# A change to a kernel

A Trainium2 kernel in raw Bass. Each change is traced through the code before it is run; then its result is given, and at the end why.

## The inputs

From the reference program:

~~~python
D_MODEL = 2048
BATCH = 1
SEQ = 256
DEPTH = 2
N_MEM = 256
HEAD_DIM = 128
N_MEM_HEADS = 4
MEM_W = N_MEM_HEADS * HEAD_DIM
MIX_W = D_MODEL - MEM_W
DN_HEADS = MIX_W // HEAD_DIM
DN_CHUNK = 64
CONV_W = 5
GM_GROUPS = MIX_W // HEAD_DIM
GM_CHUNK = 128
FFN_HIDDEN = 4 * D_MODEL
N_MIXERS = 2
N_DN_LAYERS = (DEPTH + 1) // 2
N_GM_LAYERS = DEPTH // 2
DN_IN = 4 * MIX_W + 4 * DN_HEADS + MEM_W
GM_IN = 2 * MIX_W + MEM_W
RMS_EPS = 1e-6
L2_EPS = 1e-6
kernel_name = "bidir_hybrid_deltanet_gmlp_memxattn"
_drawn_inputs = setup_inputs
def setup_inputs(seed: int = 0) -> dict:
    key = jax.random.key(seed)
    ks = jax.random.split(key, 24)
    f32 = jnp.float32
    nrm = lambda k, shape, scale: jax.random.normal(k, shape, f32) * scale
    gain = lambda k, shape: 1.0 + 0.05 * jax.random.normal(k, shape, f32)
    dt = jnp.exp(jax.random.uniform(ks[5], (N_DN_LAYERS, 2, DN_HEADS), f32)
                 * (np.log(0.1) - np.log(0.001)) + np.log(0.001))
    return {
        "x": nrm(ks[0], (BATCH, SEQ, D_MODEL), 1.0),
        "mem": nrm(ks[1], (BATCH, N_MEM, D_MODEL), 1.0),
        "mem_norm_g": gain(ks[2], (D_MODEL,)),
        "tok_norm_g": gain(ks[3], (DEPTH, D_MODEL)),
        "dn_w_in": nrm(ks[4], (N_DN_LAYERS, D_MODEL, DN_IN), D_MODEL ** -0.5),
        "dn_conv_w": nrm(ks[6], (N_DN_LAYERS, CONV_W, 3 * MIX_W), CONV_W ** -0.5),
        "dn_a_log": jnp.log(jax.random.uniform(ks[7], (N_DN_LAYERS, 2, DN_HEADS), f32, 1.0, 16.0)),
        "dn_dt_bias": dt + jnp.log(-jnp.expm1(-dt)),
        "dn_out_norm_g": gain(ks[8], (N_DN_LAYERS, HEAD_DIM)),
        "gm_w_in": nrm(ks[9], (N_GM_LAYERS, D_MODEL, GM_IN), D_MODEL ** -0.5),
        "gm_v_norm_g": gain(ks[10], (N_GM_LAYERS, MIX_W)),
        "gm_w_s": nrm(ks[11], (N_GM_LAYERS, GM_GROUPS, GM_CHUNK, GM_CHUNK), 0.5 * GM_CHUNK ** -0.5),
        "gm_b_s": gain(ks[12], (N_GM_LAYERS, GM_GROUPS, GM_CHUNK)),
        "mem_w_kv": nrm(ks[13], (DEPTH, D_MODEL, 2 * MEM_W), D_MODEL ** -0.5),
        "tok_w_out": nrm(ks[14], (DEPTH, MIX_W + MEM_W, D_MODEL), (MIX_W + MEM_W) ** -0.5),
        "ffn_norm_g": gain(ks[15], (DEPTH, D_MODEL)),
        "ffn_w1": nrm(ks[16], (DEPTH, D_MODEL, FFN_HIDDEN), D_MODEL ** -0.5),
        "ffn_w2": nrm(ks[17], (DEPTH, FFN_HIDDEN, D_MODEL), FFN_HIDDEN ** -0.5),
        "final_norm_g": gain(ks[18], (D_MODEL,)),
    }
def setup_inputs(seed=0):
    import zlib
    import numpy as np
    out = dict(_drawn_inputs(seed))
    spreads = {}
    factors = {'mem_norm_g': 8.0, 'gm_v_norm_g': 21.964, 'gm_b_s': 11.13, 'dn_out_norm_g': 3.748}
    for name, (base, spread) in spreads.items():
        noise = np.random.default_rng([zlib.crc32(name.encode()), seed]).standard_normal(out[name].shape)
        drawn = base * np.exp(spread * noise) if base else spread * noise
        out[name] = __import__('jax').numpy.asarray(drawn.astype(out[name].dtype))
    for name, factor in factors.items():
        out[name] = (out[name] * factor).astype(out[name].dtype)
    return out
~~~

## The kernel

This version passes the check below. Parts that the changes do not touch are left out, as marked.

~~~python
from contextlib import ExitStack
from itertools import chain
import numpy as np
import concourse.bass as bass
from concourse import mybir
F32 = mybir.dt.float32
F32R = mybir.dt.float32r
ACT = mybir.ActivationFunctionType
ALU = mybir.AluOpType
AX = mybir.AxisListType
P = 128
D = 2048
SEQ = 256
HD = 128
NH = 12
MIX = NH * HD
CONV = 5
HID = 8192
# ... lines 19 to 32 stand in the diff
    i = np.arange(P)
    upper = i[:, None] <= i[None, :]
    c = np.zeros((P, C_ALL), np.float32)
    c[:, C_ID:C_ID + P] = np.eye(P)
    c[:, C_UP:C_UP + P] = upper
    c[:, C_LO:C_LO + P] = upper.T
    c[:, C_BIGF:C_BIGF + P] = np.where(upper, 0.0, BIG)
    c[:, C_BIGB:C_BIGB + P] = np.where(upper.T, 0.0, BIG)
    first = (i[:, None] % 2 == 1) & (i[None, :] == i[:, None] - 1)
    c[:, C_M1L:C_M1L + P] = -first.astype(np.float32)
    c[:, C_M1T:C_M1T + P] = -first.T.astype(np.float32)
    c[:, C_ONE:C_ONE + P] = 1.0
    j = np.arange(HALF)
# ... lines 46 to 51 stand in the diff
R_FFN = (25, 60)
R_GM = 49
B_QM, B_DN, B_GM = 4, 5, 53
B_OUT = (17, 60)
B_FFN = (21, 64)
# ... lines 57 to 66 stand in the diff
A_DN2 = A_MIX0 + 4
A_MIX0B = A_DN2 + DN_AUX
A_FN0 = A_MIX0B + 2
A_FFN0 = A_FN0 + 8
A_TN1 = A_FFN0 + 32
A_WS = A_TN1 + 8
A_SG = A_WS + 3
A_ATT1 = A_SG + 6
A_MIX1 = A_ATT1 + 12
A_FN1 = A_MIX1 + 6
A_FFN1 = A_FN1 + 8
A_FFN = (A_FFN0, A_FFN1)
assert DN_AUX % 4 == 0
# ... lines 80 to 86 stand in the diff
N_SMALL = 93
def level_aux(l, direction, what):
    return DI + 6 * l + 2 * (l > 1) + {"Y": 0, "XT": 2, "XY": 4}[what] + direction
def encoder_trunk(nc, x, mem, consts, mem_norm_g, tok_norm_g, dn_w_in, dn_conv_w, dn_a_log, dn_dt_bias,
                  dn_out_norm_g, gm_w_in, gm_v_norm_g, gm_w_s, gm_b_s, mem_w_kv, tok_w_out, ffn_norm_g,
                  ffn_w1, ffn_w2, final_norm_g, out):
    ctx = ExitStack()
    sem_of = {}
    def sem(name):
        if name not in sem_of:
            sem_of[name] = ctx.enter_context(nc.semaphore(name))
        return sem_of[name]
    def sb(stack, name, shape, dt=F32):
        return stack.enter_context(nc.sbuf_tensor(name, shape, dt))
    with ctx:
        cst = sb(ctx, "cst", [P, C_ALL])
        dn = ExitStack()
        r1 = sb(dn, "r1", [P, 6192])
        tok = sb(dn, "tok", [P, 3, 2, NB])
        kqT = sb(dn, "kqT", [P, 2, 4, SEQ])
        Y = sb(dn, "Y", [P, 2, 8, P])
        attnT = sb(dn, "attnT", [P, 2, 2, 4, P])
        state_out = sb(dn, "state_out", [P, 2, 2, NB])
        pairY = sb(dn, "pairY", [P, 2, 4, P])
        gall = sb(dn, "gall", [P, 2 * G_ROWS, NH])
# ... lines 112 to 117 stand in the diff
        rs = sb(dn, "rs", [P, 3, 2, 4])
        before = ExitStack()
        wg_both = sb(before, "wg_both", [P, KT, 96], F32R)
        wg_hi, wg_lo = wg_both[:, :, 0:48], wg_both[:, :, 48:96]
        gate_T = sb(before, "gate_T", [P, SEQ])
        before.close()
        projections = sb(dn, "projections", [P, 3 * 2 * NB + 16])
        dn.close()
# ... lines 126 to 140 left out
        stage = sb(ctx, "stage", [P, STAGE])
        w_hi = sb(ctx, "w_hi", [P, SLOTS, NB], F32R)
# ... lines 143 to 162 left out
        zeros = sb(ctx, "zeros", [P, HALF])
        banks = [ctx.enter_context(nc.psum_tensor(f"pair{i}", [P, NB], F32)) for i in range(4)]
        aux = [ctx.enter_context(nc.psum_tensor(f"aux{i}", [P, NB], F32)) for i in range(4)]
# ... lines 166 to 168 left out
        ktok = Y[:].rearrange("p d (m h) i -> p d m (h i)", m=2)
# ... lines 170 to 176 left out
        NT = r1[:, 0:2048].rearrange("p (d m h i) -> p d m h i", d=2, m=2, h=4)
        XL = r1[:, 2048:4096].rearrange("p (d m h i) -> p d m h i", d=2, m=2, h=4)
        XoddT = r1[:, 4096:5120].rearrange("p (d c i) -> p d c i", d=2, c=4)
        XT0 = r1[:, 5120:6144].rearrange("p (m h i) -> p m h i", m=2, h=4)
        Xodd = r1[:, 5120:6144].rearrange("p (d x j) -> p d x j", d=2, x=8)
        Wmat = [XT0, XL[:, 1]]
# ... lines 183 to 190 stand in the diff
        kdec = [by_head(tok[:, 1, d]) for d in range(2)]
        v_tok = [by_head(tok[:, 2, m]) for m in range(2)]
        mem_tok = r1[:, 0:4096].rearrange("p (m d) -> p m d", m=2)
        junk_early = [attnT[:].rearrange("p a b h i -> p (a b h i)"), state_out[:].rearrange("p a b n -> p (a b n)")]
        early = dict(q=r1[:, 4096:5120].rearrange("p (m c) -> p m c", m=2),
                     qT=r1[:, 5120:6144].rearrange("p (h t) -> p h t", h=4),
# ... lines 197 to 202 left out
        ident = cst[:, C_ID:C_ID + P]
        ones = cst[:, C_ONE:C_ONE + P]
# ... lines 205 to 219 left out
        def drained(e, n, rounds=0):
            e.wait_ge(aux_drained[n % 4], rounds + (n // 4 + 2))
# ... lines 222 to 250 left out
        def _(sp):
# ... lines 252 to 277 left out
            sp.dma_start(cst[:, 0:P], consts[:, 0:P]).then_inc(sem("identity_loaded"), 16)
# ... lines 279 to 287 left out
            for half in range(2):
                cols = slice(half * (D // 2), (half + 1) * (D // 2))
# ... lines 290 to 301 left out
            sp.dma_start(cst[:, P:], consts[:, P:]).then_inc(sem("consts_loaded"), 16)
# ... lines 303 to 323 left out
            sp.dma_start(vgain[:], gm_v_norm_g[0:1].broadcast_to([P, MIX])).then_inc(sem("vgain_loaded"), 16)
# ... lines 325 to 329 left out
            sp.dma_start(final_gain, final_norm_g.rearrange("(a d) -> a d", a=1)
                         .broadcast_to([P, D])).then_inc(sem("final_gain_loaded"), 16)
# ... lines 332 to 339 left out
        def _(pe):
# ... lines 341 to 356 left out
            def proj_block(B, R, parity, fill=None, between=None):
                for s in range(SLABS):
                    if fill is not None:
                        drained(pe, fill[s])
# ... lines 361 to 363 left out
            def transposes(n, pieces, rounds=0):
                may_fill(pe, n, rounds)
                for col, src in pieces:
                    w = src.shape[0]
                    t = pe.transpose(aux[n % 4][0:src.shape[1], col:col + w], src, cst[0:w, C_ID:C_ID + w])
                t.then_inc(aux_filled[n % 4], 1)
# ... lines 370 to 372 left out
            def block_steps(B, R, fill=None):
                for s in range(SLABS):
                    if fill is not None:
                        drained(pe, fill[s])
# ... lines 377 to 412 left out
            def gates():
# ... lines 414 to 420 left out
                drained(pe, n)
# ... lines 422 to 426 left out
                pe.wait_ge(sem("consts_loaded"), 16)
                pe.wait_ge(sem("gate_steps"), 9)
                b = aux[n % 4]
                for m in range(2):
                    row = 2 * (G_G + m)
                    for d, c in ((0, C_UP), (1, C_LO)):
                        pe.matmul(b[:, m * 24 + d * 12:m * 24 + d * 12 + 12], cst[:, c:c + P],
                                  gall[:, row + d, :], start=True, stop=True)
                    mm = pe.matmul(b[:, 48 + m * 24:72 + m * 24], ones, gall[:, row:row + 2, :], start=True, stop=True)
                mm.then_inc(aux_filled[n % 4], 1)
                yield
            def attention(layer, n0, R):
# ... lines 439 to 444 left out
                for m in range(2):
                    for hp in range(2):
                        n = n0 + 2 + 2 * m + hp
                        drained(pe, n0 + hp)
# ... lines 449 to 460 left out
                for hp in range(2):
                    n = n0 + 10 + hp
                    drained(pe, n0 + 6 + 2 * hp)
                    drained(pe, n0 + 7 + 2 * hp)
# ... lines 465 to 472 left out
            def deltanet(g, base, rnd):
                bank = lambda n: aux[(base + n) % 4]
                fill = lambda n: may_fill(pe, base + n, rnd)
                have = lambda n: drained(pe, base + n, rnd)
                done = lambda mm, n: mm.then_inc(aux_filled[(base + n) % 4], 1)
                def product(n, lhs, rhs, width, mats, part=slice(0, P)):
                    fill(n)
                    for i in range(mats):
                        mm = pe.matmul(bank(n)[part, i * width:(i + 1) * width], lhs(i), rhs(i), start=True, stop=True)
                    done(mm, n)
                def by_tokens(X, n0):
                    pe.wait_ge(sem("silu_done"), g * 3 + (X + 1))
                    for m in range(2):
                        transposes(base + n0 + m,
                                   [(k * P, conv[X][:, k, m * P:(m + 1) * P]) for k in range(4)], rnd)
                for X in range(3):
                    for m in range(2):
                        pe.wait_ge(result_drained[m], g * 4 + (R_DN + X + 4))
# ... lines 491 to 496 stand in the diff
                yield
                by_tokens(1, DD + 2)
                yield
                yield
                for X in range(2):
                    for m in range(2):
                        have(DD + 2 * X + m)
                    for hp in range(2):
                        pair_transposes(base + DE + 2 * X + hp, tok[:, X], hp, rnd)
# ... lines 506 to 513 stand in the diff
                    have(DE + n)
                for m in range(2):
                    for hp in range(2):
                        n = DG + 2 * m + hp
                        fill(n)
                        for k in range(2):
                            hh = 2 * hp + k
                            mm = pe.matmul(bank(n)[:, k * 256:(k + 1) * 256], kqT[:, 1, hh, m * P:(m + 1) * P],
                                           kqT[:, 0:2, hh, m * P:(m + 1) * P], start=True, stop=True)
                        done(mm, n)
                yield
                yield
                for d in range(2):
                    for m in range(2):
# ... lines 528 to 533 stand in the diff
                    even = lambda c, d: XL[:, d, c // 2, 2 * (c % 2):2 * (c % 2) + 2, :].rearrange(
                        "p h (b two s) -> p h b two s", two=2, s=s)[:, :, :, 0, :]
                    for d in range(2):
                        pe.wait_ge(sem("odd_rows_ready"), g * 2 * len(LEVELS) + (2 * l + d + 1))
                        if l == 0:
                            if d == 0:
# ... lines 540 to 542 left out
                        else:
                            have(level_aux(l - 1, d, "XY"))
                        product(level_aux(l, d, "Y"), lambda c: two_of(NTodd, d, c), lambda c: even(c, d), P, 4)
                    for d in range(2):
                        pe.wait_ge(sem("odd_columns_ready"), g * 2 * len(LEVELS) + (2 * l + d + 1))
                        transposes(base + level_aux(l, d, "XT"),
                                   [(c * P, two_of(Xodd, d, c)) for c in range(4)], rnd)
                    yield
                    for d in range(2):
                        have(level_aux(l, d, "Y"))
                        have(level_aux(l, d, "XT"))
                        product(level_aux(l, d, "XY"), lambda c: XoddT[:, d, c, :], lambda c: pairY[:, d, c, :], P, 4)
                    if l == 1:
# ... lines 556 to 571 stand in the diff
                                lambda i: v_tok[d][:, 2 * hp + i, :], P, 2)
                yield
                for d in range(2):
                    have(DWV + 2 * d)
                    have(DWV + 2 * d + 1)
# ... lines 577 to 581 left out
                for X, n in ((1, DKS), (0, DQS)):
                    for d in range(2):
                        if X == 1:
                            have(DST + d)
                        product(n + d, lambda i: kqT[:, X, i, (1 - d) * P:(2 - d) * P], lambda i: S[:, d, i, :], P, 4)
                yield
                for d in range(2):
                    have(DKS + d)
                    product(DWR + d, lambda i: Wmat[d][:, 1 - d, i, :], lambda i: v_tok[1 - d][:, i, :], P, 4)
                yield
                for d in range(2):
                    have(DWR + d)
# ... lines 594 to 606 left out
            def projection_part(part, t, R):
                for n in range(4):
                    for j, p in enumerate(part):
                        if p < 6:
                            drained(pe, mix_fill[0][p])
                        else:
                            pe.wait_ge(sem("attention_split"), 1)
                        slab(t // 8, t % 8, R + n, (R + n) % 2, 2 * p, xT_hi, xT_lo, j == 0, j == len(part) - 1)
# ... lines 615 to 619 left out
            beside(deltanet(2, A_DN2, 0), projection_part(PART_A, 8 * B_OUT[0], R_OUT[0]), ALONE)
# ... lines 621 to 630 left out
            def ffn(layer, next_steps, next_fill=None):
                for half in range(2):
# ... lines 633 to 642 left out
                    def down(i, c, between):
                        for s in range(16):
                            if s == 4 and between is not None:
                                between()
                            drained(pe, A_FFN[layer] + s, half * 4)
# ... lines 648 to 659 left out
            def mixing():
# ... lines 661 to 665 left out
                for q in range(3):
                    drained(pe, A_WS + q)
# ... lines 668 to 685 left out
            def out_block(n):
                for s in range(SLABS):
                    if s < 6:
                        drained(pe, mix_fill[1][s])
# ... lines 690 to 705 left out
        def _(act):
            def split(B, s):
                for kt in (2 * s, 2 * s + 1):
                    slot = kt % SLOTS
                    act.wait_ge(landed[slot], B * 32 + 16 * (kt // SLOTS + 1))
                    act.activation(w_hi[:, slot], raw[:, slot], ACT.Copy).then_inc(hi_ready, 1)
# ... lines 712 to 733 left out
            def operand_hi(n, p, gain):
                filled(act, n)
                if gain is None:
                    act.activation(xT_hi[:, 2 * p:2 * p + 2, :], pair(n), ACT.Copy).then_inc(sem("xT_hi_ready"), 2)
# ... lines 738 to 757 left out
            drained(act, A_SMALL)
# ... lines 759 to 777 left out
            act.activation(wg_hi[:], wg, ACT.Copy).then_inc(sem("gate_hi"), 1)
# ... lines 779 to 827 left out
            def deltanet(g, base, rnd):
                fil = lambda n: filled(act, base + n, rnd)
                bank = lambda n: aux[(base + n) % 4]
                halves = lambda n: bank(n)[:].rearrange("p (k t) -> p k t", k=2)
                free = lambda ins, n: freed(ins, base + n)
# ... lines 833 to 835 left out
                def squares(X):
                    for m in range(2):
                        n = DD + 2 * X + m
                        fil(n)
                        act.activation(sq[:, 2 * X + m], bank(n)[:].rearrange("p (h i) -> p h i", h=4), ACT.Square
                                       ).then_inc(sem("head_squares"), 1)
                for X in range(3):
                    if X == 2:
                        fil(DA + 5)
                    for n in (2 * X, 2 * X + 1):
                        fil(DA + n)
                        c = 2 * (n % 2)
                        for k in range(2):
                            w = conv_w[:, bass.ds(g * 4 + (CONV // 2 * 36 + X * 12 + c + k), 1)]
                            act.activation(conv[X][:, c + k], halves(DA + n)[:, k], ACT.Copy, scale=w
                                           ).then_inc(sem("centre_tap"), 1)
                        free(act.activation(xpad[X][:, c:c + 2, 2:2 + SEQ], halves(DA + n), ACT.Copy), DA + n)
# ... lines 853 to 863 left out
                for X in range(2):
                    for hp in range(2):
                        n = DE + 2 * X + hp
                        fil(n)
                        free(act.activation(kqT[:, X, 2 * hp:2 * hp + 2, :], halves(n), ACT.Copy), n)
                yield
                for f in range(4):
                    drained(act, base + DF + f, rnd)
                    act.activation(NT[:, f // 2, f % 2], NT[:, f // 2, f % 2], ACT.Exp).then_inc(sem("decay_ready"), 1)
# ... lines 873 to 875 left out
                def odd_rows(s):
                    for d in range(2):
                        act.activation(NTodd[:, d].rearrange("p x (b s) -> p x b s", s=s),
                                       NT[:, d].rearrange("p m h (b two s) -> p (m h) b two s", two=2, s=s)[:, :, :, 1, :],
                                       ACT.Copy).then_inc(sem("odd_rows_ready"), 1)
                for m in range(2):
                    n = DH + 2 + m
# ... lines 883 to 893 stand in the diff
                        if l > 0:
                            drained(act, base + level_aux(l - 1, d, "XY"), rnd)
                        elif d == 0:
                            act.wait_ge(sem("x0_vector"), g * 2 + 2)
                        else:
                            act.wait_ge(sem("x0_pool"), g * 4 + 4)
                        act.activation(Xodd[:, d].rearrange("p x (b s) -> p x b s", s=s),
                                       XL[:, d].rearrange("p m h (b two s) -> p (m h) b two s", two=2, s=s)[:, :, :, 1, :],
                                       ACT.Copy).then_inc(sem("odd_columns_ready"), 1)
                    for d in range(2):
                        n = level_aux(l, d, "XT")
                        fil(n)
                        free(act.activation(XoddT[:, d].rearrange("p c i -> p (c i)"), bank(n)[:], ACT.Copy), n)
                    if l + 1 < len(LEVELS):
                        odd_rows(LEVELS[l + 1])
                    if l == 1:
                        silu(2)
                    yield
                    if l == 1:
                        for m in range(2):
# ... lines 914 to 925 stand in the diff
                    fil(DST + d)
                    free(act.activation(S[:, d], by_head(bank(DST + d)[:]), ACT.Copy), DST + d)
                yield
                yield
                yield
                for d in range(2):
                    drained(act, base + DO2 + d, rnd)
                for m in range(2):
                    act.activation(sq[:, m], by_head(o[:, m]), ACT.Square).then_inc(sem("out_squares"), 1)
# ... lines 935 to 960 left out
            act.activation(xT_hi[:, 12:16, :], moT[0], ACT.Copy).then_inc(sem("xT_hi_ready"), 4)
            beside(deltanet(2, A_DN2, 0), out_part(8 * B_OUT[0], 24), ALONE)
# ... lines 963 to 969 left out
            def hidden(layer, half, it, j):
                for q in range(2):
                    n = A_FFN[layer] + 2 * j + q
                    filled(act, n, half * 4 + it)
                    act.activation(hid_hi[:, bass.ds(it * 8 + (4 * j + 2 * q), 2), :], pair(n), ACT.Copy
# ... lines 975 to 1037 left out
            def out_split():
# ... lines 1039 to 1043 left out
                act.activation(xT_hi[:, 12:16, :], moT[1], ACT.Copy).then_inc(sem("xT_hi_ready"), 4)
# ... lines 1045 to 1060 left out
            for half in range(2):
                t = xn_late[:, 0, half * (D // 2):(half + 1) * (D // 2)]
                act.activation(t, t, ACT.Copy, scale=rstd[:, 0, 0:1]).then_inc(sem("output_ready0"), 1)
        @block.vector
        def _(dve):
# ... lines 1066 to 1094 left out
            def sum_squares(src, junk, m, k=0):
                dve.tensor_tensor_reduce(out=junk, in0=src, in1=src, scale=1.0, scalar=0.0, op0=ALU.mult,
                                         op1=ALU.add, accum_out=stat[:, k, m:m + 1]).then_inc(sem(f"squares_summed{m}"), 1)
# ... lines 1098 to 1113 left out
            def over(v, n):
                return v.unsqueeze(1).broadcast_to([P, n, v.shape[1]])
# ... lines 1116 to 1124 left out
            drained(dve, A_SMALL)
# ... lines 1126 to 1140 left out
            dve.tensor_tensor(wg_lo[:], wg, wg_hi[:].bitcast(F32), ALU.subtract).then_inc(sem("gate_weights_split"), 1)
# ... lines 1142 to 1147 left out
            def gates():
# ... lines 1149 to 1153 left out
                freed(dve.tensor_tensor(gate_T[0:96, :], gate_T[0:96, :], aux[n % 4][0:96, SEQ:], ALU.add), n)
# ... lines 1155 to 1158 left out
                for m in range(2):
                    dve.tensor_scalar(gt[:, m], aux[n % 4][:, m * 96:m * 96 + 48], rstd[:, 0, m:m + 1], None, ALU.mult
                                      ).then_inc(sem("gate_scaled"), 1)
                dve.wait_ge(sem("gate_scaled"), 2)
                for m in range(2):
                    e = dve.scalar_tensor_tensor(out=gt[:, m], in0=aux[n % 4][:, m * 96 + 48:m * 96 + 96],
                                                 scalar=rstd[:, 0, m:m + 1], in1=gt[:, m], op0=ALU.mult, op1=ALU.add)
# ... lines 1166 to 1168 left out
                drained(dve, n)
                dve.wait_ge(sem("gate_rows_loaded"), 32)
                dve.tensor_tensor(gtmp[:, 0], gt[:, :, 0:24], over(rows24[:, 1], 2), ALU.add).then_inc(steps, 1)
                dve.wait_ge(steps, 1)
                dve.tensor_scalar(gtmp[:, 1], gtmp[:, 0], -1.0, None, ALU.mult).then_inc(steps, 1)
# ... lines 1174 to 1179 left out
                dve.tensor_tensor(gtmp[:, 0], gtmp[:, 0], gtmp[:, 4], ALU.add).then_inc(steps, 1)
                dve.wait_ge(steps, 5)
                dve.tensor_tensor(gtmp[:, 0], gtmp[:, 0], over(rows24[:, 0], 2), ALU.mult).then_inc(steps, 1)
                dve.wait_ge(steps, 6)
                gm = lambda a: gall[:, 2 * a:2 * a + 4, :].rearrange("p (m d) h -> p m (d h)", m=2)
                dve.tensor_scalar(gm(G_G), gtmp[:, 0], -1.0, None, ALU.mult).then_inc(steps, 1)
                dve.tensor_scalar(gtmp[:, 3], gtmp[:, 3], 1.0, None, ALU.add).then_inc(steps, 1)
# ... lines 1187 to 1192 left out
                drained(dve, n)
                dve.tensor_copy(gm(G_GC), gx[:, 0:48].rearrange("p (m c) -> p m c", m=2)).then_inc(steps, 1)
                dve.tensor_tensor(gtmp[:, 0].rearrange("p m c -> p (m c)"), gx[:, 48:96], gx[:, 0:48], ALU.subtract
# ... lines 1196 to 1198 left out
                dve.tensor_scalar(gm(G_NEG), gm(G_EGC), -1.0, None, ALU.mult).then_inc(steps, 1)
                yield
            def attention(layer, n0):
                prob = buffers[layer]["prob"]
                yield
                for j in range(4):
# ... lines 1205 to 1209 left out
                    dve.tensor_scalar(nmax[:, 2 * j:2 * j + 2], amax[:, 2 * j:2 * j + 2], -(HD ** -0.5), None, ALU.mult
# ... lines 1211 to 1213 left out
                for j in range(4):
                    drained(dve, n0 + 2 + j)
                dve.reciprocal(arec[:], asum[:]).then_inc(sem("sum_inverse"), 1)
                dve.wait_ge(sem("sum_inverse"), layer + 1)
                for j in range(4):
                    t = prob[:, j // 2, 2 * (j % 2):2 * (j % 2) + 2, :]
                    dve.tensor_tensor(t, t, arec[:, 2 * j:2 * j + 2].unsqueeze(2).broadcast_to([P, 2, SEQ]), ALU.mult
# ... lines 1221 to 1225 left out
            def deltanet(g, base, rnd):
                fil = lambda n: filled(dve, base + n, rnd)
                have = lambda n: drained(dve, base + n, rnd)
                bank = lambda n: aux[(base + n) % 4]
                heads = lambda n: by_head(bank(n)[:])
                free = lambda ins, n: freed(ins, base + n)
                beta = lambda m, d, hh: gs[:, 2 * (G_BETA + m) + d, hh:hh + 1]
                taps = sem("conv_tap")
                def convolve(X, *steps):
                    for i in steps:
                        tap = (0, 1, 3, 4)[i]
                        if i == 0:
                            have(DA + 2 * X)
                            have(DA + 2 * X + 1)
                        for c in range(4):
                            w = conv_w[:, bass.ds(g * 4 + (tap * 36 + X * 12 + c), 1)]
                            if i > 0:
                                dve.wait_ge(taps, g * 48 + (16 * X + 4 * (i - 1) + c + 1))
                            dve.scalar_tensor_tensor(out=conv[X][:, c], in0=xpad[X][:, c, tap:tap + SEQ], scalar=w,
                                                     in1=conv[X][:, c], op0=ALU.mult, op1=ALU.add).then_inc(taps, 1)
                def square_sums(X):
                    for m in range(2):
                        dve.wait_ge(sem("head_squares"), g * 4 + (2 * X + m + 1))
                        dve.tensor_reduce(ss[:, X, m], sq[:, 2 * X + m], AX.X, ALU.add).then_inc(sem("head_sums"), 1)
                    f = float(HD) if X == 0 else 1.0
                    dve.wait_ge(sem("head_sums"), g * 6 + (3 * X + 2))
                    dve.tensor_scalar(ss[:, X], ss[:, X], f, f * EPS, ALU.mult, ALU.add).then_inc(sem("head_sums"), 1)
                def normalise(X):
                    for m in range(2):
# ... lines 1255 to 1260 stand in the diff
                convolve(0, 2, 3)
                yield
                convolve(1, 0, 1)
                yield
# ... lines 1265 to 1276 stand in the diff
                yield
                convolve(2, 1)
# ... lines 1279 to 1286 stand in the diff
                for m in range(2):
                    for hp in range(2):
                        n = DG + 2 * m + hp
                        fil(n)
                        view = bank(n)[:].rearrange("p (k two i) -> p k two i", k=2, two=2)
                        for d in range(2):
                            dve.tensor_tensor(attnT[:, d, m, 2 * hp:2 * hp + 2, :], view[:, :, 0, :],
                                              NT[:, d, m, 2 * hp:2 * hp + 2, :], ALU.mult).then_inc(sem("attn_ready"), 1)
                        dve.wait_ge(sem("attn_ready"), g * 8 + (2 * (2 * m + hp) + 2))
                        for d in range(2):
                            for k in range(2):
                                hh = 2 * hp + k
                                e = dve.scalar_tensor_tensor(out=NT[:, d, m, hh, :], in0=view[:, k, 1, :],
                                                             scalar=beta(m, d, hh), in1=NT[:, d, m, hh, :],
                                                             op0=ALU.mult, op1=ALU.mult)
                                if (d, k) != (1, 1):
                                    e.then_inc(sem("n_part"), 1)
                        free(e, n)
                yield
                yield
                for m in range(2):
                    n = DH + m
                    fil(n)
# ... lines 1310 to 1315 stand in the diff
                    for d in range(2):
                        n = level_aux(l, d, "Y")
                        fil(n)
                        for side in range(2):
                            part = slice(side * HALF, (side + 1) * HALF)
                            e = dve.tensor_tensor(pairY[part, d, :, part], heads(n)[part, :, part],
                                                  mask[part].unsqueeze(1).broadcast_to([HALF, 4, HALF]), ALU.mult)
                            if side == 0:
                                e.then_inc(sem("y_half"), 1)
                        free(e, n)
                    if l == 0:
                        convolve(2, 2)
                    yield
                    for d in range(2):
                        n = level_aux(l, d, "XY")
                        fil(n)
                        t = XL[:, d].rearrange("p m h (b two s) -> p (m h) b two s", two=2, s=s)[:, :, :, 0, :]
                        free(dve.tensor_tensor(t, t, bank(n)[:].rearrange("p (x b s) -> p x b s", x=8, s=s),
                                               ALU.subtract), n)
                    if l == 0:
                        convolve(2, 3)
                    yield
                yield
                def new_values(d, m, n, heads_of=slice(0, 4)):
                    fil(n)
                    k = heads_of.stop - heads_of.start
                    b = gs[:, 2 * (G_BETA + m) + d, heads_of].unsqueeze(2).broadcast_to([P, k, P])
                    free(dve.tensor_tensor(v_new[d][:, heads_of], heads(n)[:, 0:k], b, ALU.mult), n)
                for d in range(2):
                    for hp in range(2):
                        new_values(d, d, DWV + 2 * d + hp, slice(2 * hp, 2 * hp + 2))
                yield
                for d in range(2):
                    fil(DO1 + d)
                    free(dve.tensor_copy(o[:, d], bank(DO1 + d)[:]), DO1 + d)
                yield
                for n, kind in ((DKS, G_NEG), (DQS, G_EGC)):
                    for d in range(2):
                        m = 1 - d
                        fil(n + d)
                        if n == DQS:
                            have(DO1 + m)
                        dst = v_tok[m] if n == DKS else by_head(o[:, m])
                        for i in range(4):
                            e = dve.scalar_tensor_tensor(out=dst[:, i], in0=heads(n + d)[:, i],
                                                         scalar=gs[:, 2 * (kind + m) + d, i:i + 1],
                                                         in1=dst[:, i], op0=ALU.mult, op1=ALU.add)
                            if i < 3:
                                e.then_inc(sem("head_part"), 1)
                        free(e, n + d)
# ... lines 1366 to 1369 left out
                for d in range(2):
                    m = 1 - d
                    fil(DO2 + d)
                    have(DQS + d)
                    free(dve.tensor_tensor(o[:, m], o[:, m], bank(DO2 + d)[:], ALU.add), DO2 + d)
                for m in range(2):
                    dve.wait_ge(sem("out_squares"), g * 2 + (m + 1))
                    dve.tensor_reduce(ss[:, 2, m], sq[:, m], AX.X, ALU.add).then_inc(sem("out_sums"), 1)
                dve.wait_ge(sem("out_sums"), g * 3 + 2)
                dve.tensor_scalar(ss[:, 2], ss[:, 2], 1.0 / HD, EPS, ALU.mult, ALU.add).then_inc(sem("out_sums"), 1)
                yield
                dve.wait_ge(sem("out_rstd"), g + 1)
                for m in range(2):
                    om = by_head(o[:, m])
                    dve.tensor_tensor(om, om, rows(rs[:, 2, m], P), ALU.mult).then_inc(sem("out_normed"), 1)
                for m in range(2):
                    dve.wait_ge(result_drained[m], g * 4 + (R_DN + 3))
                for m in range(2):
                    dve.wait_ge(sem("out_normed"), g * 2 + (m + 1))
                    t = mix[:, m, bass.ds(g * NB, NB)]
                    dve.tensor_tensor(t, o[:, m], t, ALU.mult).then_inc(sem("mixed"), 1)
# ... lines 1391 to 1403 left out
            def out_part(part, t, R):
                for n in range(4):
                    for j in range(len(part)):
                        split((t + 2) // 8, (t + 2) % 8)
                        if j == len(part) - 1:
                            slab_done(dve, t)
                            for m in range(2):
                                v = h[:, m, n * NB:(n + 1) * NB]
                                free_result(dve.tensor_tensor(v, v, banks[2 * ((R + n) % 2) + m][:], ALU.add), m)
# ... lines 1413 to 1417 left out
            dve.tensor_tensor(xT_lo[:, 12:16, :], moT[0], xT_hi[:, 12:16, :].bitcast(F32), ALU.subtract
                              ).then_inc(sem("attention_split"), 1)
            beside(deltanet(2, A_DN2, 0), out_part(PART_A, 8 * B_OUT[0], R_OUT[0]), ALONE)
# ... lines 1421 to 1489 left out
            def mixing():
# ... lines 1491 to 1494 left out
                for m in range(2):
                    dve.scalar_tensor_tensor(out=vg[:, m], in0=vg[:, m], scalar=rstd[:, 1, m:m + 1], in1=vgain[:],
                                             op0=ALU.mult, op1=ALU.mult).then_inc(sem("v_normalised"), 1)
                    yield
                for m in range(2):
                    for q in range(3):
# ... lines 1501 to 1503 left out
                        freed(dve.tensor_tensor(by_head(mix[:, m, q * NB:(q + 1) * NB]), by_head(aux[n % 4][:]),
                                                rows(bias, P), ALU.add), n)
                    yield
            def gate(b):
                for m in range(2):
                    dve.wait_ge(result_drained[m], R_GM + 4 + b + 3)
                for m in range(2):
                    if b == 0:
                        for q in range(3):
                            drained(dve, A_SG + 3 * m + q)
                    t = mix[:, m, b * NB:(b + 1) * NB]
                    dve.tensor_tensor(t, t, ug[:, m, b * NB:(b + 1) * NB], ALU.mult).then_inc(sem("gated"), 1)
# ... lines 1516 to 1519 left out
            def out_split():
                for step, pairs in enumerate(MIX_REFILL):
                    if step == 1:
                        gate(1)
                    if step == 8:
                        gate(2)
                        dve.wait_ge(sem("xT_hi_ready"), 92)
                        dve.tensor_tensor(xT_lo[:, 12:16, :], moT[1], xT_hi[:, 12:16, :].bitcast(F32), ALU.subtract
# ... lines 1528 to 1544 left out
            dve.tensor_reduce(stat[:, 0], parts[:], AX.X, ALU.add).then_inc(sem("final_sums"), 1)
            dve.wait_ge(sem("gained"), 8)
            norm_known(dve, N_FINAL)
            for half in range(2):
                t = xn_late[:, 1, half * (D // 2):(half + 1) * (D // 2)]
                dve.tensor_scalar(t, t, rstd[:, 0, 1:2], None, ALU.mult).then_inc(sem("output_ready1"), 1)
        @block.gpsimd
        def _(pool):
            def inverse_root(dst, src, width, mult, eps, name, first):
                pool.tensor_scalar(dst, src, mult, eps, ALU.mult, ALU.add).then_inc(sem(name), 1)
                pool.wait_ge(sem(name), first + 1)
# ... lines 1556 to 1562 left out
            pool.memset(zeros[:], 0.0).then_inc(sem("filled_constants"), 1)
# ... lines 1564 to 1568 left out
            pool.wait_ge(sem("gate_exps"), 6)
            for hp in range(2):
                drained(pool, A_ATT0 + 10 + hp)
            def deltanet(g, base, rnd):
                fil = lambda n: filled(pool, base + n, rnd)
                have = lambda n: drained(pool, base + n, rnd)
# ... lines 1575 to 1594 stand in the diff
                    pool.tensor_tensor(v_pad[:, :, c:c + 2], z, z, ALU.add).then_inc(sem("v_padded"), 1)
                for X in range(2):
                    pool.wait_ge(sem("head_sums"), g * 6 + (3 * X + 3))
                    pool.tensor_tensor(flat(rs[:, X]), flat(ss[:, X]), neg_half[:], ALU.pow).then_inc(sem("head_rstd"), 1)
                for m in range(2):
                    have(DG + 2 * m)
                    have(DG + 2 * m + 1)
                    dst = XL[:, 1, m]
                    pool.tensor_tensor(dst, NT[:, 1, m], over(cst[:, C_M1L:C_M1L + P]), ALU.mult).then_inc(sem("x0_pool"), 1)
                    pool.wait_ge(sem("x0_pool"), g * 4 + (2 * m + 1))
                    pool.tensor_tensor(dst, dst, over(ident), ALU.add).then_inc(sem("x0_pool"), 1)
                for d in range(2):
                    pool.tensor_tensor(kdec[d], kdec[d], heads(gs[:, 2 * (G_EKD + d) + d, :]), ALU.mult
                                       ).then_inc(sem("kdec_done"), 1)
# ... lines 1609 to 1614 stand in the diff
            def square_hidden(layer, half, it, j):
                for m in range(2):
                    pool.wait_ge(result_drained[m], half * 12 + it * 2 + (R_FFN[layer] + j + 3))
                t = relu[:, j].rearrange("p m n -> p (m n)")
                pool.tensor_tensor(t, t, t, ALU.mult).then_inc(sem("squared"), 1)
            def ffn(layer):
# ... lines 1621 to 1635 left out
def kernel(**inputs):
# ... lines 1637 to 1645 left out
    args["consts"] = nc.dram_tensor("in_consts", (P, C_ALL), F32, kind="ExternalInput").ap()
# ... lines 1647 to 1650 left out
~~~

## The check

Each version is built for the chip and then run in the instruction-level simulator with its race detector on. The run must end, and the outputs must be finite and agree with the reference within bounds. A version can fail by a data race, a semaphore race, a deadlock, NaN or inf, wrong values, a read of memory that it has not written, or a refusal by the build. The simulator fills memory that was never written with NaN and refuses most reads of bytes that still belong to an earlier tile.

## Change 1, to the kernel above

~~~diff
--- before.py
+++ after.py
@@ -19,14 +19,16 @@
 NB = 512
 KT = D // P
 SLABS = 8
-STAGE = 22528
+STAGE = 22784
 SLOTS = 8
 EPS = 1e-6
 LEVELS = (2, 4, 8, 16, 32, 64)
 HALF = P // 2
 BIG = 1e30
 C_ID, C_UP, C_LO, C_BIGF, C_BIGB, C_M1L, C_M1T, C_ONE, C_LEV = (0, 128, 256, 384, 512, 640, 768, 896, 1024)
-C_ALL = C_LEV + len(LEVELS) * HALF
+C_DH = C_LEV + len(LEVELS) * HALF
+C_DF = C_DH + 4
+C_ALL = C_DF + 60
 G_G, G_GC, G_EGC, G_EKD, G_BETA, G_NEG = 0, 2, 4, 6, 8, 10
 G_ROWS = 12
 def shape_constants():
@@ -46,6 +48,11 @@
     for n, s in enumerate(LEVELS):
         ok = (i[:, None] % HALF) // s == j[None, :] // s
         c[:, C_LEV + n * HALF:C_LEV + (n + 1) * HALF] = ok
+    for first in (0, 32):
+        for r in range(16):
+            m, d, hh = r // 8, r // 4 % 2, r % 4
+            c[first + r, C_DH + hh] = 1.0
+            c[first + r, C_DF + 2 * d + m] = 1.0
     return c
 R_KV, R_QM, R_DN = 0, 4, 5
 R_OUT = (17, 56)
@@ -57,10 +64,10 @@
 PART_A = (0, 1, 2, 3, 6, 7)
 PART_B = (4, 5)
 A_SMALL, A_MEMN, A_KT, A_XN, A_GATE, A_ATT0, A_DN = 0, 2, 10, 14, 22, 25, 37
-DA, DD, DE, DF, DG, DH, DI = 0, 6, 10, 14, 18, 22, 26
+DA, DGC, DD, DE, DF, DG, DH, DI = 0, 6, 7, 11, 15, 19, 23, 27
 DV = DI + 12
 DFT = DI + 6 * len(LEVELS) + 2
-DWV = DFT + 4
+DWV = DFT + 3
 DST, DO1, DKS, DQS, DWR, DO2 = DWV + 4, DWV + 6, DWV + 8, DWV + 10, DWV + 12, DWV + 14
 DN_AUX = DO2 + 2
 A_MIX0 = A_DN + 2 * DN_AUX
@@ -80,7 +87,7 @@
 REFILL = ((), (0,), (1,), (2,), (3,), (4,), (5,), (), (), (6, 7))
 REFILL_OUT = ((), (), (0,), (1,), (2,), (3,), (), (4,), (5,), (6, 7))
 REFILL_FIRST = ((2,), (3,), (4,), (5,), (6,), (7,))
-ALONE = range(15, 24)
+ALONE = range(16, 25)
 MIX_REFILL = ((), (0,), (1,), (2,), (3,), (), (), (), (), (4,), (5,))
 N_MEM, N_X, N_FFN0, N_TOK1, N_V, N_FFN1, N_FINAL = range(7)
 GN_MEM, GN_TOK, GN_FFN, GN_OUT, GN_BS = 0, 16, 48, 80, 81
@@ -112,6 +119,7 @@
         gs = sb(dn, "gs", [P, 2 * G_ROWS, 4])
         gx = sb(dn, "gx", [P, 96])
         gt = sb(dn, "gt", [P, 2, 48])
+        gc_wide = sb(dn, "gc_wide", [P, P])
         gtmp = sb(dn, "gtmp", [P, 5, 2, 24])
         rows24 = sb(dn, "rows24", [P, 2, 24])
         ss = sb(dn, "ss", [P, 3, 2, 4])
@@ -183,8 +191,8 @@
         S = state_out[:, 0].rearrange("p d (h i) -> p d h i", h=4)
         o = state_out[:, 1]
         NTodd = Y[:, 0].rearrange("p (d x) i -> p d (x i)", d=2).rearrange("p d (x i) -> p d x i", x=8)
-        g_up = Y[:].rearrange("p d (b h) i -> p (d b) h i", b=2)
-        g_big = state_out[:].rearrange("p a b (h i) -> p (a b) h i", h=4)
+        gc_rows = Y[:, 1, 0:4, :]
+        gc_minus = Y[:, 1, 4:8, :]
         sq = attnT[:].rearrange("p a b h i -> p (a b) h i")
         by_head = lambda t: t.rearrange("p (h i) -> p h i", h=4)
         v_new = [by_head(tok[:, 0, d]) for d in range(2)]
@@ -491,6 +499,8 @@
                     for hp in range(2):
                         pair_transposes(base + DA + 2 * X + hp, proj[:, X], hp, rnd)
                     yield
+                pe.wait_ge(sem("gate_columns"), g * 2 + 2)
+                transposes(base + DGC, [(0, gc_wide[:])], rnd)
                 by_tokens(0, DD)
                 yield
                 yield
@@ -506,8 +516,8 @@
                 yield
                 for f in range(4):
                     fill(DF + f)
-                    pe.wait_ge(sem("decay_operands"), g * 8 + (2 * f + 1))
-                    done(pe.matmul(bank(DF + f)[:], ones, g_up[:, f].rearrange("p h i -> p (h i)"),
+                    have(DGC)
+                    done(pe.matmul(bank(DF + f)[:], gc_minus[:, f, :], gc_rows.rearrange("p h i -> p (h i)"),
                                    start=True, stop=True), DF + f)
                 yield
                 for n in range(4):
@@ -528,6 +538,7 @@
                         have(DG + 2 * m)
                         have(DG + 2 * m + 1)
                         transposes(base + DH + 2 * d + m, [(k * P, NT[:, d, m, k, :]) for k in range(4)], rnd)
+                yield
                 yield
                 two_of = lambda t, d, c: t[:, d, 2 * c:2 * c + 2, :].rearrange("p x j -> p (x j)")
                 for l, s in enumerate(LEVELS):
@@ -556,16 +567,15 @@
                         by_tokens(2, DV)
                     yield
                 have(level_aux(len(LEVELS) - 1, 0, "XY"))
-                for m in range(2):
-                    for hp in range(2):
-                        transposes(base + DFT + 2 * m + hp,
-                                   [(k * P, XL[:, 0, m, 2 * hp + k, :]) for k in range(2)], rnd)
+                transposes(base + DFT, [(k * P, XL[:, 0, 0, k, :]) for k in range(4)], rnd)
+                for hp in range(2):
+                    transposes(base + DFT + 1 + hp, [(k * P, XL[:, 0, 1, 2 * hp + k, :]) for k in range(2)], rnd)
+                for m in range(2):
+                    have(DV + m)
                 yield
                 have(level_aux(len(LEVELS) - 1, 1, "XY"))
-                for n in range(4):
+                for n in range(3):
                     have(DFT + n)
-                for m in range(2):
-                    have(DV + m)
                 for d in range(2):
                     for hp in range(2):
                         product(DWV + 2 * d + hp, lambda i: Wmat[d][:, d, 2 * hp + i, :],
@@ -883,11 +893,12 @@
                     fil(n)
                     act.wait_ge(sem("x0_pool"), g * 4 + (2 * m + 1))
                     free(act.activation(NT[:, 1, m].rearrange("p h i -> p (h i)"), bank(n)[:], ACT.Copy), n)
-                for m in range(2):
-                    drained(act, base + DG + 2 * m, rnd)
-                    drained(act, base + DG + 2 * m + 1, rnd)
+                for n in range(4):
+                    drained(act, base + DG + n, rnd)
+                for m in range(2):
                     drained(act, base + DH + 2 + m, rnd)
                 odd_rows(LEVELS[0])
+                yield
                 yield
                 for l, s in enumerate(LEVELS):
                     for d in range(2):
@@ -914,12 +925,13 @@
                             fil(DV + m)
                             free(act.activation(tok[:, 2, m], bank(DV + m)[:], ACT.Copy), DV + m)
                     yield
-                for m in range(2):
-                    for hp in range(2):
-                        n = DFT + 2 * m + hp
-                        fil(n)
-                        free(act.activation(XT0[:, m, 2 * hp:2 * hp + 2, :],
-                                            bank(n)[:, 0:2 * P].rearrange("p (h i) -> p h i", h=2), ACT.Copy), n)
+                fil(DFT)
+                free(act.activation(XT0[:, 0], by_head(bank(DFT)[:]), ACT.Copy), DFT)
+                for hp in range(2):
+                    n = DFT + 1 + hp
+                    fil(n)
+                    free(act.activation(XT0[:, 1, 2 * hp:2 * hp + 2, :],
+                                        bank(n)[:, 0:2 * P].rearrange("p (h i) -> p h i", h=2), ACT.Copy), n)
                 yield
                 yield
                 for d in range(2):
@@ -1255,6 +1267,13 @@
                         n = DD + 2 * X + m
                         dve.wait_ge(sem("head_rstd"), g * 2 + (X + 1))
                         free(dve.tensor_tensor(by_head(tok[:, X, m]), heads(n), rows(rs[:, X, m], P), ALU.mult), n)
+                def decay_rows():
+                    fil(DGC)
+                    spread = lambda part: bank(DGC)[part, 0:P].unsqueeze(1).broadcast_to([16, 4, P])
+                    wide = lambda c, part: cst[part, c:c + 4].unsqueeze(2).broadcast_to([16, 4, P])
+                    top, low = slice(0, 16), slice(32, 48)
+                    dve.tensor_tensor(gc_rows[top], spread(top), wide(C_DH, top), ALU.mult).then_inc(sem("decay_half"), 1)
+                    free(dve.tensor_tensor(gc_minus[low], spread(low), wide(C_DF, low), ALU.mult), DGC)
                 dve.wait_ge(sem("padded"), g * 2 + 2)
                 convolve(0, 0, 1)
                 yield
@@ -1265,12 +1284,13 @@
                 convolve(1, 2)
                 square_sums(0)
                 yield
+                convolve(1, 3)
                 normalise(0)
-                convolve(1, 3)
                 yield
                 dve.wait_ge(sem("v_padded"), g * 2 + 2)
                 convolve(2, 0)
                 yield
+                decay_rows()
                 square_sums(1)
                 yield
                 normalise(1)
@@ -1279,8 +1299,8 @@
                 yield
                 for f in range(4):
                     fil(DF + f)
-                    dve.wait_ge(sem("decay_operands"), g * 8 + (2 * f + 2))
-                    free(dve.tensor_tensor(NT[:, f // 2, f % 2], heads(DF + f), g_big[:, f], ALU.subtract), DF + f)
+                    c = (C_BIGF, C_BIGB)[f // 2]
+                    free(dve.tensor_tensor(NT[:, f // 2, f % 2], heads(DF + f), over(cst[:, c:c + P], 4), ALU.subtract), DF + f)
                 yield
                 dve.wait_ge(sem("decay_ready"), g * 4 + 4)
                 dve.wait_ge(sem("head_sums"), g * 6 + 6)
@@ -1310,6 +1330,7 @@
                     free(dve.tensor_tensor(XL[:, 0, m], heads(n), over(cst[:, C_M1L:C_M1L + P], 4), ALU.mult), n)
                     have(n)
                     dve.tensor_tensor(XL[:, 0, m], XL[:, 0, m], over(ident, 4), ALU.add).then_inc(sem("x0_vector"), 1)
+                yield
                 yield
                 for l, s in enumerate(LEVELS):
                     mask = cst[:, C_LEV + l * HALF:C_LEV + (l + 1) * HALF]
@@ -1575,20 +1596,13 @@
                 heads = lambda v: v.unsqueeze(2).broadcast_to([P, 4, P])
                 over = lambda v: v.unsqueeze(1).broadcast_to([P, 4, P])
                 flat = lambda t: t.rearrange("p m h -> p (m h)")
-                def decay_operands(f):
-                    d, m = f // 2, f % 2
-                    c = (C_UP, C_LO)[d]
-                    pool.tensor_tensor(g_up[:, f], over(cst[:, c:c + P]), heads(gs[:, 2 * (G_G + m) + d, :]), ALU.mult
-                                       ).then_inc(sem("decay_operands"), 1)
-                    c = (C_BIGF, C_BIGB)[d]
-                    pool.tensor_tensor(g_big[:, f], over(cst[:, c:c + P]), heads(gs[:, 2 * (G_GC + m) + d, :]), ALU.add
-                                       ).then_inc(sem("decay_operands"), 1)
                 for c in (0, 2 + SEQ):
                     pool.memset(qk_pad[:, :, :, c:c + 2], 0.0).then_inc(sem("padded"), 1)
                 pool.tensor_copy(gs[:], gall[:, :, bass.ds(g * 4, 4)]).then_inc(sem("group_gates"), 1)
                 pool.wait_ge(sem("group_gates"), g + 1)
-                for f in range(4):
-                    decay_operands(f)
+                gc = gs[:, 2 * G_GC:2 * G_GC + 4, :].rearrange("p r h -> p (r h)")
+                pool.tensor_tensor(gc_wide[:, 0:16], gc, zeros[:, 0:16], ALU.add).then_inc(sem("gate_columns"), 1)
+                pool.tensor_tensor(gc_wide[:, 32:48], zeros[:, 0:16], gc, ALU.subtract).then_inc(sem("gate_columns"), 1)
                 have(DA + 5)
                 z = zeros[:, 0:2].unsqueeze(1).broadcast_to([P, 4, 2])
                 for c in (0, 2 + SEQ):
@@ -1609,6 +1623,14 @@
                 pool.wait_ge(sem("out_sums"), g * 3 + 3)
                 pool.tensor_tensor(flat(rs[:, 2]), flat(ss[:, 2]), neg_half[:], ALU.pow).then_inc(sem("out_rstd"), 1)
                 pool.wait_ge(sem("mixed"), g * 2 + 2)
+            pool.memset(gc_wide[:], 0.0).then_inc(sem("gate_rows_cleared"), 1)
+            pool.memset(Y[:, 1], 0.0).then_inc(sem("gate_rows_cleared"), 1)
+            pool.wait_ge(sem("consts_loaded"), 16)
+            pool.wait_ge(sem("gate_rows_cleared"), 2)
+            wide = lambda c: cst[:, c:c + 4].unsqueeze(2).broadcast_to([P, 4, P])
+            pool.tensor_copy(gc_rows[32:48], wide(C_DH)[32:48]).then_inc(sem("gate_rows_cleared"), 1)
+            pool.tensor_copy(gc_minus[0:16], wide(C_DF)[0:16]).then_inc(sem("gate_rows_cleared"), 1)
+            pool.wait_ge(sem("gate_rows_cleared"), 4)
             with pool.Fori(0, 2) as g:
                 deltanet(g, A_DN, g * (DN_AUX // 4))
             deltanet(2, A_DN2, 0)
~~~

### Trace

1. Hunks in diff order.
- Constants: `STAGE` goes from 22528 to 22784; `C_DH`=1408, `C_DF`=1412, `C_ALL`=1472.
- `shape_constants` fills 0/1 selectors in rows 0-15 and 32-47.
- Aux numbers: new `DGC`=6; DD to DI rise by one; `DWV = DFT + 3`.
- `ALONE` shifts by one.
- New SBUF tensor `gc_wide` [128,128].
- `g_up` and `g_big` are replaced by `gc_rows`, `gc_minus` in `Y[:,1]`.
- PE: waits `gate_columns`, transposes into DGC, new DF matmuls, an extra yield, DFT in three fills, the `have(DV + m)` waits moved.
- ACT: reordered waits, an extra yield, three DFT drains.
- DVE: `decay_rows`, `convolve(1, 3)` moved, BIG taken from `cst`, an extra yield.
- Pool: `decay_operands` removed; `gate_columns`, `gate_rows_cleared` added.

2. Do the aux numbers stay gapless? DA 0-5, DGC 6, DD 7-10, DE 11-14, DF 15-18, DG 19-22, DH 23-26, DI 27. Level 0 is 27-32, level 1 is 33-38, DV 39-40, level 2 starts at 27+12+2=41, level 5 is 59-64. DFT = 27+38 = 65, using 65, 66, 67; DWV = 68. Before, DFT was 64 and DWV 68, so DN_AUX stays 84, a multiple of 4. Each number has one fill and one drain: `free(..., DGC)` on DVE, three DFT frees on ACT.

3. Can the new rotation deadlock? DD+3=10 shares a bank with DGC=6, so PE's `by_tokens(1, DD + 2)` needs DGC drained. DVE issues `decay_rows()` before `square_sums(1)`, which is what needs those fills. `decay_rows` needs only `fil(DGC)`, issued by PE before `by_tokens(0, DD)`. That needs `gate_columns`, which Pool gives before `have(DA + 5)`, so Pool waits on nothing later for it. DD=7 and 8 now need DA+3 and DA+4 drained. ACT frees DA+4 in its X loop; the placement of ACT's `squares` calls (853 to 863) is left out, so this one stays unseen. PE already waits there for `silu_done`.

4. Later fills. DF 15-18 need DE 11-14, freed by ACT. DG 19 needs DF 15, freed by DVE. DI 27 needs DH 23. DFT 65 needs 61, the level-5 XT of d=0, drained on ACT. DWV 68 needs 64, the XY drain awaited by `have(level_aux(len(LEVELS) - 1, 1, "XY"))`. DWV+1=69 needs DFT, which ACT frees. The moved `have(DV + m)` concerns drains ACT made at level 1, long before.

5. Yields. PE: three in the X loop, then y4 to y6, by_tokens(1) in segment 6, DF in 9, DG in 10, DH in 12. DVE: `decay_rows` in 6, DF in 9, DG in 10, DH in 12. The three engines each add one yield at the same place, before the levels. ALONE moves 15-23 to 16-24, so it still covers the same level segments. Interleaving remains aligned.

6. Is the algebra the same? Pool flattens `gs[:, 2 * G_GC:2 * G_GC + 4, :]`, so column r = 8m+4d+hh, matching `m, d, hh = r // 8, r // 4 % 2, r % 4`. Columns 32-47 hold 0 - gc. After the transpose, partition r holds gc over tokens. `gc_rows` is gc·DH on 0-15 and DH on 32-47; `gc_minus` is DF on 0-15 and -gc·DF on 32-47, with column 2d+m = f. out[i,(h j)] = gc[j] - gc[i] for the one r matching f and h. The old form was gc[j] - (BIG + gc[i]), and DVE now subtracts BIG from `(C_BIGF, C_BIGB)[f // 2]`. Equal, with products by 0 or 1 only.

7. Are all contraction rows written? K is 128. `pool.memset(Y[:, 1], 0.0)` zeroes everything, then constant rows are copied once after `gate_rows_cleared` reaches 2. DVE writes only `gc_rows[0:16]` and `gc_minus[32:48]`. `NTodd` is `Y[:, 0]`, so the constants survive all three groups. `gc_wide` is zeroed too, so no NaN enters the transpose.

8. Does the memset of `Y[:, 1]` hit live data, since `ktok` is a view of Y? Pool first passes `drained(pool, A_ATT0 + 10 + hp)`, numbers 35 and 36. The key transposes are A_KT 10-13, issued earlier on PE, and the tensor engine page says MATMULs complete in program order. The readers are done.

9. Visibility of the constant rows to PE: Pool waits `gate_rows_cleared` 4 before the loop, then raises `gate_columns`, which PE awaits at g*2+2 (2, 4, 6, against two increments per group). DVE's writes follow DGC's fill. The first `decay_rows` op raises `decay_half`, which nobody awaits; PE awaits only the second op's free. The Trainium skill calls VectorE strict FIFO and says a next op normally starts only after the pipe empties, so the second completion covers the first.

10. Reuse across groups. Pool rewrites `gc_wide` after `mixed` at g*2+2, which follows all of the group. DVE rewrites `gc_rows` after the next DGC fill, issued by PE behind the previous DF matmuls.

11. Waits lost with `decay_operands`. DVE reads `beta` from `gs` at DG: ordered by Pool, `gate_columns`, PE, `fil(DGC)`. `cst` for BIG: PE awaited `consts_loaded` in `gates`, and Pool awaits it too, ahead of `gate_columns`. `state_out` loses Pool's write; S is written by ACT after DST and o by DVE after DO1, both behind PE fills.

12. `zeros[:, 0:16]` is now read sooner on Pool. The memset is by the same engine; lines 1564 to 1568 are left out, and several semaphore waits stand between, among them those on `gate_rows_cleared`, which Pool instructions issued after the memset raise.

13. Legality. Partition starts 0 and 32 match across output, PSUM and `cst` operands; DVE has one PSUM input each. Pool touches SBUF only. `XT0[:, 0]` and `by_head(bank)` are both [128,4,128], and four 128-wide transposes fill one bank. XT0 overlays Xodd, whose transposes precede DFT on PE.

14. Space: the dn tensors shown sum to 22480 words, 22608 with `gc_wide`, inside 22784. Growth is 1280 bytes per partition; the total cannot be formed from the printed lines.

15. Moved `convolve(1, 3)`: tap counts keep their order, 16X+4(i-1)+c+1, since `normalise` raises no taps.

16. Forecast: no fault is found. The riskiest new access is PE's read of all 128 rows of `gc_rows`, closed by `have(DGC)` together with Pool's `pool.wait_ge(sem("gate_rows_cleared"), 4)`. What remains is unseen space and the unprinted ACT lines. The version is expected to pass.

Verdict before the run: it passes the check (chance of passing: 82 in 100).

### Result

The version passed the check. It also gave the right result on a Trainium2 chip.

## Why change 1 passed

A near version read memory that it had not written, or went out of bounds:

~~~text
RuntimeError: Attempt to read data for sbuf tensor w_hi (id: 38) accessed memory that's potentially conflicting with
  - projections (line 107, 
~~~

From that version to this one:

~~~diff
--- before.py
+++ after.py
@@ -20,5 +20,5 @@
 KT = D // P
 SLABS = 8
-STAGE = 22528
+STAGE = 22784
 SLOTS = 8
 EPS = 1e-6
@@ -29,5 +29,5 @@
 C_DH = C_LEV + len(LEVELS) * HALF
 C_DF = C_DH + 4
-C_ALL = C_DF + 4
+C_ALL = C_DF + 60
 G_G, G_GC, G_EGC, G_EKD, G_BETA, G_NEG = 0, 2, 4, 6, 8, 10
 G_ROWS = 12
~~~

The easiest place to break is the space that the new `gc_wide` takes. The `dn` tensors are allocated right after `cst`, `dn` is closed, and `stage` then takes the region over, with `w_hi` allocated after it. The code thus keeps its own rule: `STAGE` must be at least the sum of the `dn` tensors.

The printed shapes add up, in words per partition, to 22480 without `gc_wide` and 22608 with its 128. The former `STAGE = 22528` had 48 words to spare and cannot take 128 more. `projections`, the last tensor in `dn`, then runs 80 words (320 bytes) past the end of `stage`, into `w_hi`.

The near version's message names that pair: a read of `w_hi` conflicts with `projections`. `STAGE = 22784` leaves 176 words free, and the version passed. The other line that differs, `C_ALL = C_DF + 60`, widens `cst`, which is allocated ahead of both `dn` and `stage`, so by these sums it does not change the overlap. An overlap of padding or alignment beyond these sums is not shown.

The new decay product also holds. Pool clears `Y[:, 1]` and writes the constant rows, and it enters the loop only behind `pool.wait_ge(sem("gate_rows_cleared"), 4)`. `NTodd` lives in `Y[:, 0]`, so those rows last through all three groups, and PE reads them after `have(DGC)`.

The trace in hindsight. Step 14 decided the space question: its 22480, 22608 and 22784 words and its growth of 1280 bytes recount correctly, though it ranked the `gc_rows` read as the riskier place. The aux numbers in steps 2 to 4 recount too (DFT 65, DWV 68, DN_AUX 84).

Step 3 left the order of the `squares` calls open and step 12 the lines after the `zeros` memset. Step 8 also rests on left-out lines for the readers of `ktok`. Step 9 leans on the pipe emptying between two VectorE ops, which the Trainium skill's page on VectorE says is not a data-visibility fence. The pass shows that the unprinted order of `squares` does not deadlock in the simulator and, since the version was built, that the total space fits; the chip run gave the right result but proves no ordering.

To carry over. When a tensor is added to a group whose region a later fixed-size buffer takes over, add up the group in words and compare it with that buffer's constant, because the overflow lands in the next tensor.
